# A change to a kernel

A Trainium2 kernel in raw Bass. Each change is traced through the code before it is run; then its result is given, and at the end why.

## The inputs

From the reference program:

~~~python
D_MODEL = 1024
BATCH = 1
SEQ = 256
DEPTH = 2
CTX_LEN = 256
GRID_W = 64
HEAD_DIM = 64
ROPE_THETA = 10000.0
QBLK = 128
EPS = 1e-6
A_HEADS = (D_MODEL // 2) // HEAD_DIM
A_KV_HEADS = A_HEADS // 4
A_WIDTH = A_HEADS * HEAD_DIM
B_WIDTH = D_MODEL - A_WIDTH
CONV_WIDTH = 31
AB_IN = A_WIDTH + 2 * A_KV_HEADS * HEAD_DIM + 2 * B_WIDTH
C_HEADS = (D_MODEL // 2) // HEAD_DIM
C_KV_HEADS = C_HEADS // 4
C_WIDTH = C_HEADS * HEAD_DIM
WINDOW = 128
D_WIDTH = D_MODEL - C_WIDTH
POOL_SIZES = (2, 4, 8, 16)
POOL_GROUP_WIDTH = D_WIDTH // len(POOL_SIZES)
CD_IN = C_WIDTH + 2 * C_KV_HEADS * HEAD_DIM + D_WIDTH
N_EXPERT_GROUPS = 4
EXPERTS_PER_GROUP = 8
N_EXPERTS = N_EXPERT_GROUPS * EXPERTS_PER_GROUP
TOP_K_INNER = 2
D_EXPERT = D_MODEL // 2
MOE_BLOCK = 128
HGRN_WIDTH = D_MODEL // 2
HGRN_HEAD_DIM = 128
HGRN_HEADS = HGRN_WIDTH // HGRN_HEAD_DIM
HGRN_CHUNK = 64
HGRN_PROJ = 4 * HGRN_WIDTH
RWKV_WIDTH = D_MODEL // 2
RWKV_HEAD_DIM = 64
RWKV_DECAY_LORA = 64
ATTN_HEADS = 8
def setup_inputs(seed=0):
    out = dict(first_inputs(seed))
    for name, value in second_inputs(seed + 1).items():
        if name != "x":
            out[name + "_2"] = value
    return out
def setup_inputs(seed=0):
    import zlib
    import numpy as np
    out = dict(_drawn_inputs(seed))
    spreads = {}
    factors = {'ln1_g': 5.782,
     'q_norm_a': 8.0,
     'k_norm_a': 8.0,
     'conv_b': 4.134,
     'conv_ln_g': 4.976,
     'conv_ln_b': 5.574,
     'q_norm_c': 8.0,
     'k_norm_c': 8.0,
     'sink_c': 8.0,
     'pool_scale': 7.378,
     'rt_grp_b': 23.633,
     'rt_exp_b': 17.955,
     'hgrn_lb_2': 10.117,
     'hgrn_onorm_2': 16.802,
     'rwkv_w2_2': 39.844,
     'rwkv_a2_2': 4.577,
     'rwkv_kk_2': 200.0,
     'rwkv_ka_2': 3.124,
     'rwkv_ln_w_2': 18.529,
     'rwkv_ln_b_2': 49.417,
     'q_norm_2': 42.744,
     'k_norm_2': 48.271,
     'ple_norm_2': 27.156,
     'ln2_g': 3.194,
     'mlp_norm_2': 3.914,
     'rwkv_rk_2': 3.243}
    for name, (base, spread) in spreads.items():
        noise = np.random.default_rng([zlib.crc32(name.encode()), seed]).standard_normal(out[name].shape)
        drawn = base * np.exp(spread * noise) if base else spread * noise
        out[name] = jnp.asarray(drawn.astype(out[name].dtype))
    for name, factor in factors.items():
        out[name] = (out[name] * factor).astype(out[name].dtype)
    return out
~~~

## The kernel

This version passes the check below. Parts that the changes do not touch are left out, as marked.

~~~python
from contextlib import ExitStack
import numpy as np
import concourse.bass as bass
from concourse import mybir
P = 128
F32 = mybir.dt.float32
I32 = mybir.dt.int32
ALU = mybir.AluOpType
ACT = mybir.ActivationFunctionType
AX = mybir.AxisListType
D = 1024
KC = D // P
SEQ = 256
NX = SEQ // P
FFN = 4 * D
NEXP, NGRP = 32, 4
EPG = NEXP // NGRP
DE = D // 2
HALF = D // 2
HC = HALF // P
TAPS = 31
HD = 64
CH = 16
NCH = P // CH
EPS = 1e-6
LN_EPS = 64e-5
BIG = 1e30
LOW = -87.0
PANEL = 4096
HEAD2 = 128
PLE = 256
def pack(entries):
    at, off = {}, 0
    for name, width in entries:
# ... lines 35 to 37 left out
CONSTS, NCONST = pack([
# ... lines 39 to 41 left out
    ("eye_pair", 64), ("eps", 1), ("expert", NEXP), ("group", NEXP), ("token", 4), ("rowsel", 2 * P),
])
TABLES, NTABLE = pack([("band", NX * 512), ("pool", NX * 4 * SEQ), ("causal", NX * SEQ)])
COLS, NCOL = pack([
    ("ln1_0", KC), ("ln1_1", KC), ("ln2_0", KC), ("ln2_1", KC), ("cond", 2 * KC),
    ("conv_w", HC * TAPS), ("conv_b", HC), ("conv_g", HC), ("conv_lb", HC), ("pool_scale", HC),
# ... lines 48 to 50 left out
ROWS, NROW = pack([
    ("qa", HD), ("ka", HD), ("qc", HD), ("kc", HD), ("q2", HEAD2), ("k2", HEAD2), ("sink", 8),
    ("rtb_0", NGRP + NEXP), ("rtb_1", NGRP + NEXP),
])
class Signal:
    def __init__(self, sem):
        self.sem, self.sent, self.seen = sem, 0, {}
    def wait(self, eng, n=1):
        self.seen[eng.engine] = self.seen.get(eng.engine, 0) + n
        eng.wait_ge(self.sem, self.seen[eng.engine])
class Steps:
    def __init__(self, eng, order):
        self.eng, self.order = eng, order
    def __call__(self, ins, signal=None):
        s = signal or self.order
        ins.then_inc(s.sem, 1)
        s.sent += 1
        self.eng.wait_ge(s.sem, s.sent)
class Banks:
    def __init__(self, banks, full, freed):
        self.banks, self.full, self.freed = banks, full, freed
        self.filling = self.taking = 0
    def claim(self, pe):
        n = self.filling
        self.filling += 1
        if n >= len(self.banks):
            pe.wait_ge(self.freed.sem, n - len(self.banks) + 1)
        return self.banks[n % len(self.banks)]
# ... lines 79 to 81 left out
    def take(self, eng):
        n = self.taking
        self.taking += 1
        eng.wait_ge(self.full.sem, n + 1)
        return self.banks[n % len(self.banks)]
def build_program(nc, d):
    with ExitStack() as ctx:
        def signal(name):
            return Signal(ctx.enter_context(nc.semaphore(name)))
# ... lines 91 to 98 left out
        bigi = ctx.enter_context(nc.sbuf_tensor("bigi", [P, 24], I32))
        zeros_i = ctx.enter_context(nc.sbuf_tensor("zeros_i", [P, P], I32))[:, :]
        ibuf = ctx.enter_context(nc.sbuf_tensor("ibuf", [P, 8], mybir.dt.uint32))[:, :]
        expert_ids = ctx.enter_context(nc.sbuf_tensor("expert_ids", [P, NEXP + 8], I32))[:, :]
        pool_passed = ctx.enter_context(nc.semaphore("pool_passed"))
        psum = [ctx.enter_context(nc.psum_tensor(f"bank{i}", [P, 512], F32)) for i in range(8)]
        def view(off, *dims, p0=0, p1=P):
# ... lines 106 to 108 left out
            if len(dims) > 1:
                ap = ap.rearrange(f"p ({' '.join(names)}) -> p {' '.join(names)}",
                                  **dict(zip(names[1:], dims[1:])))
            return ap
        class Space:
            def __init__(self, off, size):
                self.off, self.end = off, off + size
            def take(self, *dims):
                o = self.off
                self.off += int(np.prod(dims))
                assert self.off <= self.end, (self.off, self.end)
                return view(o, *dims)
# ... lines 121 to 125 left out
        def const(name, *dims):
            o, w = CONSTS[name]
            return view(CONST + o, *(dims or (w,)))
        def col(name, *dims):
            o, w = COLS[name]
            return view(CONST + NCONST + o, *(dims or (w,)))
# ... lines 132 to 134 left out
        x = view(X, 4, D)
        hT = view(HT, KC, 512)
        gates = view(GATES, 4, D)
        ident = const("ident")
        ones = const("ones")
        loaded = signal("params_loaded")
        panel_full = [signal(f"panel_full{i}") for i in range(6)]
        panel_used = signal("panel_used")
        dve_banks = Banks(psum[0:4], signal("dve_bank_full"), signal("dve_bank_freed"))
        act_banks = Banks(psum[4:7], signal("act_bank_full"), signal("act_bank_freed"))
        dve_to_pe = signal("dve_result_for_pe")
        dve_to_act = signal("dve_result_for_act")
        dve_to_pool = signal("dve_result_for_pool")
        dve_to_sp = signal("dve_result_for_sp")
# ... lines 149 to 154 stand in the diff
        stage_loaded = signal("stage_table_loaded")
        pe_done = signal("pe_loop_done")
        out_written = signal("out_written")
# ... lines 158 to 179 left out
        def load_table(name, *pairs):
            for dst, src in pairs:
                sp.dma_start(dst, src).then_inc(stage_loaded.sem, 16)
                stage_loaded.sent += 16
            stage_at[name] = stage_loaded.sent
# ... lines 185 to 193 left out
        pe, dve, act, pool, sp = nc.tensor, nc.vector, nc.scalar, nc.gpsimd, nc.sync
        V = Steps(dve, signal("dve_order"))
        A = Steps(act, signal("act_order"))
        G = Steps(pool, signal("pool_order"))
        def tell(steps, sig):
            steps.eng.sem_inc(sig.sem, 1)
            sig.sent += 1
        def bcast(ap, *dims):
            return ap.broadcast_to([ap.shape[0], *dims])
        def mid(ap, n):
            return ap.unsqueeze(1).broadcast_to([ap.shape[0], n, ap.shape[1]])
        def last(ap, n):
            return ap.unsqueeze(len(ap.shape)).broadcast_to([*ap.shape, n])
        def mm(out, lhsT, rhs, start, stop):
            return pe.matmul(out, lhsT, rhs, start=start, stop=stop, skip_group_check=True)
        def stt(out, in0, scalar, in1, op0=ALU.mult, op1=ALU.add):
            return dve.scalar_tensor_tensor(out=out, in0=in0, scalar=scalar, in1=in1, op0=op0, op1=op1)
        def product(bank, cols, pairs, banks):
            for i, (w, m) in enumerate(pairs):
                ins = mm(bank, w, m, i == 0, i == len(pairs) - 1)
            return ins
        def full(banks, ins):
            ins.then_inc(banks.full.sem, 1)
        def used(ins_panel):
            pass
        def load_stage():
            def sp_part():
                items = [(const_sb, d["consts"]), (col_sb, d["cols"]), (row_sb, d["rows"]),
                         (x[:, 0:2, :], d["ctx"].rearrange("a (t p) n -> p (a t) n", p=P)),
                         (x[:, 2:4, :], d["x"].rearrange("a (t p) n -> p (a t) n", p=P))]
                for dst, src in items:
                    sp.dma_start(dst, src).then_inc(loaded.sem, 16)
                loaded.sent = 16 * len(items)
# ... lines 227 to 230 left out
        def mod_stage(i):
            work = Space(WORK, WORK1)
            mod_row, mod_b = work.take(6 * D), work.take(6 * D)
            cond = small[:, 96:96 + 2 * KC].rearrange("p (c r) -> p c r", r=2)
            raw = col("cond", KC, 2)
# ... lines 236 to 241 stand in the diff
                load_table(f"mod_b{i}", (mod_b[0:2, :], d["mod_b"][i]))
                for n in first[6:]:
# ... lines 244 to 248 left out
            def dve_part():
# ... lines 250 to 258 left out
                for k, at in enumerate((8, 32)):
                    V(stt(norm_a[:, k], mod_col[:, at:at + KC, :], 1.0,
                          last(col(f"ln{k + 1}_{i}"), 2), ALU.add, ALU.mult))
# ... lines 262 to 265 left out
            def pe_part():
                if i == 0:
                    act_to_pe.wait(pe)
                for n in first:
# ... lines 270 to 280 left out
                for g in range(4):
                    at = (2 if g < 2 else 5) * D
                    for h in range(2):
                        b = dve_banks.claim(pe)
                        r = g % 2
                        full(dve_banks, mm(b[:, :], const("rowsel", 2, P)[0:2, r, :],
# ... lines 287 to 290 left out
        def pe_used(n):
            b = psum[7]
            mm(b[0:2, 0:2], ident[0:2, 0:2], ident[0:2, 0:2], True, True).then_inc(panel_used.sem, 1)
            panel_used.sent += 1
            assert panel_used.sent == n + 1
        def norm_stage(tiles, gain, shift=None, first_tile=0):
            ssq, rstd = small[:, 0:4], small[:, 4:8]
            junk = view(WORK + WORK1 - 3072, D)
            xn = view(WORK + WORK1 - 2048, 2, D)
# ... lines 300 to 302 left out
            def dve_part():
                tell(V, dve_to_act)
                for k, t in enumerate(tiles):
                    act_to_dve.wait(dve)
# ... lines 307 to 322 left out
            def act_part():
                dve_to_act.wait(act)
                for k, t in enumerate(tiles):
                    m = slice(k, k + 1)
                    A(act.activation(junk, x[:, t, :], ACT.Square, accum_out=ssq[:, m]))
                    A(act.activation(rstd[:, m], ssq[:, m], ACT.Ln, bias=const("eps"), scale=1.0 / D))
                    A(act.activation(rstd[:, m], rstd[:, m], ACT.Exp, scale=-0.5))
                    tell(A, act_to_dve)
                for k, t in enumerate(tiles):
# ... lines 332 to 339 left out
            def pe_part():
                act_at[0] = act_banks.filling
                for k, t in enumerate(tiles):
                    dve_to_pe.wait(pe)
                    for h, banks in enumerate((dve_banks, act_banks)):
                        b = banks.claim(pe)
# ... lines 346 to 348 left out
                        full(banks, ins)
# ... lines 350 to 352 left out
        def rows_of_panel(n, tiles, width, lhs, banks=None):
            banks = banks or dve_banks
            w = open_panel(pe, n)
            kc = w.shape[1]
            for t in tiles:
                b = banks.claim(pe)
                for c in range(kc):
                    ins = mm(b[:, 0:width], lhs(c, t), w[:, c, :], c == 0, c == kc - 1)
                full(banks, ins)
            pe_used(n)
        def cols_of_panel(n, nblocks, ntok, off=0, banks=None):
            banks = banks or dve_banks
            w = open_panel(pe, n)
            for j in range(nblocks):
                b = banks.claim(pe)
                for c in range(KC):
                    ins = mm(b[:, 0:ntok], w[:, c, P * j:P * j + P], hT[:, c, off:off + ntok], c == 0, c == KC - 1)
                full(banks, ins)
# ... lines 371 to 373 left out
        def exp_of(act_out, act_in, scale=1.0, func=ACT.Exp):
            dve_to_act.wait(act)
            A(act.activation(act_out, act_in, func, scale=scale))
            tell(A, act_to_dve)
        def ask_act():
            tell(V, dve_to_act)
            act_to_dve.wait(dve)
# ... lines 381 to 391 left out
        def attention(units, hd, q_of, k_of, v_of, o_of, scale, mask_of, sink_of, buf):
# ... lines 393 to 408 left out
            def pe_part():
                for n in range(min(2, N)):
                    scores(n)
                for n, (h, t, nk) in enumerate(units):
# ... lines 413 to 424 left out
            def highest(n):
# ... lines 426 to 428 left out
                b = act_banks.banks[at % len(act_banks.banks)]
# ... lines 430 to 441 left out
                tell(V, dve_to_act)
# ... lines 443 to 450 left out
            def dve_part():
                for n in range(min(2, N)):
                    highest(n)
                for n, (h, t, nk) in enumerate(units):
                    act_to_dve.wait(dve)
# ... lines 456 to 464 left out
            def act_part():
                for n, (h, t, nk) in enumerate(units):
                    k = slice(n % 4, n % 4 + 1)
                    dve_to_act.wait(act)
# ... lines 469 to 480 left out
                    tell(A, act_to_dve)
# ... lines 482 to 486 left out
        def head_norm_rope(src, heads, gain_of, cos, sin, hd, tmp, rope=True):
# ... lines 488 to 490 left out
            sq = tmp[:, 0:n * hd].rearrange("p (h e) -> p h e", e=hd)
            ss = small[:, 16:16 + n]
            V(dve.tensor_tensor(sq, v, v, ALU.mult))
            V(dve.tensor_reduce(ss, sq, AX.X, ALU.add))
# ... lines 495 to 497 left out
        def gain_rope(steps, src, v, ss, gain_of, cos, sin, hd, tmp, rope):
# ... lines 499 to 502 left out
            for a, b_, g in gain_of:
                times(src[:, a:b_, :], src[:, a:b_, :], mid(g, b_ - a))
# ... lines 505 to 510 left out
            c, s = mid(cos, n), mid(sin, n)
# ... lines 512 to 517 left out
        def norm_act(n):
            ss = small[:, 16:16 + n]
            dve_to_act.wait(act)
            A(act.activation(ss, ss, ACT.Ln))
            A(act.activation(ss, ss, ACT.Exp, scale=-0.5))
            tell(A, act_to_dve)
# ... lines 524 to 528 left out
        def transposed_pe(src, tiles, heads):
            for h in heads:
                b = dve_banks.claim(pe)
                for k, t in enumerate(tiles):
# ... lines 533 to 538 stand in the diff
            qkv = work.take(4, 12, HD)
            pad = TAPS // 2
            cpad = work.take(HC, 2, SEQ + 2 * pad)
            acc = work.take(HC, 512)
            sq = work.take(HC, 512)
            e = work.take(2, 512)
            w = d["w_in_ab"][0]
            ps = [add_panel(krows(w, 768 + 512 * k, 1280 + 512 * k), KC, 512) for k in range(2)]
# ... lines 547 to 552 stand in the diff
            def pe_part():
                value, gate = open_panel(pe, ps[0]), open_panel(pe, ps[1])
                for j in range(HC):
                    for w_, banks in ((value, dve_banks), (gate, act_banks)):
                        b = banks.claim(pe)
                        for c in range(KC):
                            ins = mm(b[:, :], w_[:, c, P * j:P * j + P], hT[:, c, :], c == 0, c == KC - 1)
                        full(banks, ins)
# ... lines 561 to 564 left out
                for src in (acc, sq):
# ... lines 566 to 568 left out
                        ins = mm(b[:, :], ones, src[:, j, :], j == 0, j == HC - 1)
                    full(dve_banks, ins)
            def dve_part():
# ... lines 572 to 593 stand in the diff
                V(dve.tensor_tensor(sq, acc, acc, ALU.mult))
                tell(V, dve_to_pe)
                b = dve_banks.take(dve)
                V(dve.tensor_scalar(e[:, 0, :], b[:, :], 1.0 / HALF, EPS, ALU.mult, ALU.add), dve_banks.freed)
                ask_act()
# ... lines 599 to 605 stand in the diff
                    b = act_banks.take(act)
                    if j >= 2:
# ... lines 608 to 613 stand in the diff
                for t in range(4):
                    b = act_banks.take(act)
                    A(act.activation(qkv[:, t, 8:12, :].rearrange("p h e -> p (h e)"), b[:, 0:256], ACT.Copy), act_banks.freed)
                for t in range(4):
# ... lines 618 to 622 left out
                    A(act.activation(ss, ss, ACT.Ln, bias=const("eps"), scale=1.0 / HD))
                    A(act.activation(ss, ss, ACT.Exp, scale=-0.5))
                    tell(A, act_to_pool)
                for _ in range(2):
                    dve_to_act.wait(act)
                rsqrt_act(e[:, 0, :])
                for j in range(HC):
                    dve_to_act.wait(act)
# ... lines 631 to 637 stand in the diff
                              [(0, 8, row("qa")), (8, 10, row("ka"))], const("cos", 4, 32)[:, t],
                              const("sin", 4, 32)[:, t], HD, view(HT + 1024, 1024), t >= 2)
                tell(G, pool_to_pe)
            return dict(sp=sp_part, pe=pe_part, dve=dve_part, act=act_part, pool=pool_part), bT
        def attention_stage(i, w, w_out, other_T, tiles_q, names, windowed):
# ... lines 643 to 655 left out
            cos, sin = const("cos", 4, 32), const("sin", 4, 32)
# ... lines 657 to 728 left out
        def pool_stage():
# ... lines 730 to 756 left out
            def dve_part():
# ... lines 758 to 764 left out
                for g in range(4):
                    b = dve_banks.take(dve)
# ... lines 767 to 775 stand in the diff
            rt_w = work.take(KC, NR)
            logit = work.take(nt, NR)
            gpad, gtop = work.take(nt, 8), work.take(nt, 8)
            etop = work.take(nt, 8)
            picks = work.take(nt, 2)
            gidx = work.take(nt)
            one_hot = work.take(2, nt, NEXP)
            both = work.take(nt, NEXP)
            place = work.take(nt, NEXP + 0)
            prod = work.take(2, nt, NEXP)
            pos, slot, over = work.take(2, nt), work.take(2, nt), work.take(2, nt)
            gsum, ratio, wt = work.take(nt), work.take(nt), work.take(2, nt)
            counts, extra, ends, starts = (work.take(NEXP) for _ in range(4))
            past = work.take(extra_max, NEXP)
            experts_f, nb_f, tmp1 = work.take(NEXP + 8), work.take(1), work.take(1)
            over_base = work.take(2, nt)
            xg, xgT = work.take(2, D), work.take(2, KC, P)
            hid, hidT = work.take(2, DE), work.take(2, DE // P, P)
            ex, y = work.take(2, DE), work.take(2, D)
            h_row = view(work.off - 9216, nt, D)
            yg = view(work.off - 9216, 4, D)
            comb = view(work.off - 9216 + 4096, D)
            NB = 16
            experts_i = expert_ids[:, 0:blocks_max]
            slot_i, token_i = bigi[:, 0:2 * nt], bigi[:, 8:12]
            list_i = [bigi[:, 12 + s:13 + s] for s in range(2)]
# ... lines 802 to 808 stand in the diff
            def sem(name):
                return ctx.enter_context(nc.semaphore(f"moe{i}_{name}"))
# ... lines 811 to 813 left out
            lists_ready, h_written, y_back = sem("lists_ready"), sem("h_written"), sem("y_back")
            xT_ps, xT_sb = sem("xT_in_psum"), sem("xT_in_sbuf")
# ... lines 816 to 822 stand in the diff
            wbuf = [[view(RING + (3 * s + k) * PANEL, *((KC, DE) if k < 2 else (DE // P, D))) for k in range(3)]
                    for s in range(2)]
            def n_blocks(eng):
                more = eng.value_load(bigi[0:1, NB:NB + 1], min_val=0, max_val=extra_max)
                return eng.snap(more + NEXP, min_val=NEXP, max_val=blocks_max)
            def sp_part():
                dve_to_sp.wait(sp)
                load_table(f"router{i}", (rt_w, krows(d["rt_w"][i])))
                for b in range(2):
                    for k, w in enumerate((wg, wu, wd)):
# ... lines 833 to 841 left out
                with sp.Fori(2, nb, 2) as b:
                    for s in range(2):
                        e = sp.value_load(expert_ids[0:1, bass.ds((b + s).with_bounds(min_val=0, max_val=blocks_max - 1), 1)],
                                          min_val=0, max_val=NEXP - 1)
                        for k, (w, free) in enumerate(((wg, g_ps), (wu, u_ps), (wd, d_ps))):
# ... lines 847 to 852 stand in the diff
                pool.dma_start(lists.rearrange("(p a) o -> p (a o)", p=P), zeros_i[:, 0:blocks_max]).then_inc(lists_ready, 16)
                pool.wait_ge(lists_ready, 16)
                dve_to_pool.wait(pool)
                for k in range(nt):
                    for j in range(2):
                        c = j * nt + k
                        pool.indirect_dma_start(out=lists, out_offset=bass.IndirectOffsetOnAxis(ap=slot_i[:, c:c + 1], axis=0),
# ... lines 860 to 865 stand in the diff
                    if free is not None:
                        pool.wait_ge(xT_ps, free)
# ... lines 868 to 878 left out
                with pool.Fori(2, nb, 2) as b:
                    for s in range(2):
                        fetch((b + s).with_bounds(min_val=2, max_val=blocks_max - 1), s, b + s - 1)
                act_to_pool.wait(pool)
                for k in range(nt):
                    if k >= 2:
                        dve_to_pool.wait(pool)
                    for j in range(2):
                        c = j * nt + k
                        pool.indirect_dma_start(out=yg[:, 2 * (k % 2) + j, :], out_offset=None, in_=results,
                                                in_offset=bass.IndirectOffsetOnAxis(ap=slot_i[:, c:c + 1], axis=0))\
                            .then_inc(y_back, 16)
                    pool.wait_ge(y_back, 32 * (k + 1))
                    tell(G, pool_to_dve)
            def pe_part():
                dve_banks.settled(pe)
                table_in(pe, f"router{i}")
                for k in range(nt):
# ... lines 897 to 900 left out
                for k in range(nt):
# ... lines 902 to 908 left out
                for k in range(nt):
                    for m in range(k + 1):
                        mm(b[:, NEXP * k:NEXP * k + NEXP], const("before") if m == k else ones, both[:, m, :],
                           m == 0, m == k)
                for k in range(nt):
                    ins = mm(b[:, NEXP * nt:NEXP * nt + NEXP], ones, both[:, k, :], k == 0, k == nt - 1)
# ... lines 915 to 965 left out
                whole(nb - 1, 1, False)
                hidT_of(nb - 1, 1)
# ... lines 968 to 975 stand in the diff
                    V(dve.tensor_tensor(logit[:, k, :], b[:, 0:NR], row(f"rtb_{i}"), ALU.add), dve_banks.freed)
                V(dve.memset(gpad, -BIG))
                V(dve.tensor_copy(gpad[:, :, 0:NGRP], logit[:, :, 0:NGRP]))
                for k in range(nt):
# ... lines 980 to 986 left out
                V(dve.tensor_tensor(both, mid(const("group"), nt), last(gidx, NEXP), ALU.is_equal))
                V(dve.tensor_scalar(both, both, 1.0, BIG, ALU.subtract, ALU.mult))
                V(dve.tensor_tensor(both, both, logit[:, :, NGRP:NR], ALU.add))
                for k in range(nt):
# ... lines 991 to 993 left out
                for j in range(2):
                    V(dve.tensor_tensor(one_hot[:, j], mid(const("expert"), nt), last(picks[:, :, j], NEXP), ALU.is_equal))
# ... lines 996 to 1002 left out
                for k in range(nt):
# ... lines 1004 to 1009 left out
                for j in range(2):
                    V(dve.tensor_tensor(prod[:, j], one_hot[:, j],
                                        b[:, 0:NEXP * nt].rearrange("p (k e) -> p k e", e=NEXP), ALU.mult))
                V(dve.tensor_copy(counts, b[:, NEXP * nt:NEXP * nt + NEXP]), dve_banks.freed)
                V(dve.tensor_scalar(extra, counts, float(P), None, ALU.is_gt))
                for m in range(2, nt):
                    V(stt(extra, counts, float(P * m), extra, ALU.is_gt, ALU.add))
                V(dve.tensor_tensor_scan(ends, ones[:, 0:NEXP], extra, 0.0, ALU.mult, ALU.add))
# ... lines 1018 to 1020 left out
                for j in range(2):
                    V(dve.tensor_tensor(prod[:, j], one_hot[:, j], mid(starts, nt), ALU.mult))
                    V(dve.tensor_reduce(over_base[:, j], prod[:, j], AX.X, ALU.add))
                    V(dve.tensor_tensor(over_base[:, j], over_base[:, j], picks[:, :, j], ALU.subtract))
                    V(stt(slot[:, j], picks[:, :, j], float(P), pos[:, j]))
                V(dve.tensor_scalar(over_base, over_base, float(P), float((NEXP - 1) * P), ALU.mult, ALU.add))
# ... lines 1027 to 1034 stand in the diff
                V(dve.tensor_scalar(experts_f[:, NEXP:blocks_max], experts_f[:, NEXP:blocks_max], float(NEXP - 1), None, ALU.min))
                V(dve.tensor_copy(experts_i, experts_f[:, 0:blocks_max]))
                V(dve.memset(nb_f, 0.0))
                for m in range(nt):
                    V(dve.tensor_scalar(tmp1, ends[:, NEXP - 1:NEXP], float(2 * m), 2.0, ALU.is_gt, ALU.mult))
                    V(dve.tensor_tensor(nb_f, nb_f, tmp1, ALU.add))
                V(dve.tensor_copy(bigi[:, NB:NB + 1], nb_f))
                tell(V, dve_to_pool)
                tell(V, dve_to_sp)
                tell(V, dve_to_pe)
                tell(V, dve_to_act)
# ... lines 1046 to 1084 left out
                for k in range(nt):
                    pool_to_dve.wait(dve)
# ... lines 1087 to 1089 left out
                    if k + 2 < nt:
                        tell(V, dve_to_pool)
# ... lines 1092 to 1104 stand in the diff
                    if reuse:
                        act.wait_ge(hid_sb, b - 1)
                    act.activation(ex[:, s, :], psum[0][:, :], ACT.Silu).then_inc(e_sb, 1)
                def results_out(b, s, reuse=True):
# ... lines 1109 to 1114 left out
                    act.dma_start(results.rearrange("(b p) n -> b p n", p=P)[bass.ds(b, 1)].rearrange("b p n -> (b p) n"),
                                  y[:, s, :]).then_inc(y_out[s], 16)
                def bound(b):
                    return b.with_bounds(min_val=0, max_val=blocks_max - 1)
# ... lines 1119 to 1130 left out
                results_out(bound(nb - 1), 1)
                for s in range(2):
# ... lines 1133 to 1138 stand in the diff
        AD_RAW = X + 1088
        WORK2 = (2 * PANEL, WORK + WORK1 - 2 * PANEL)
# ... lines 1141 to 1143 left out
        def rsqrt_act(v):
            dve_to_act.wait(act)
            A(act.activation(v, v, ACT.Ln))
            A(act.activation(v, v, ACT.Exp, scale=-0.5))
            tell(A, act_to_dve)
# ... lines 1149 to 1160 left out
        def hgrn_stage(oT):
# ... lines 1162 to 1176 left out
            assert work.off <= RWKV_U
# ... lines 1178 to 1185 left out
            def pe_part():
# ... lines 1187 to 1189 left out
                for k, n in enumerate(rwkv_ps):
                    cols_of_panel(n, 4 if k < 3 else 2, SEQ, banks=act_banks)
                dve_to_pe.wait(pe)
                def scores(n):
                    h, B = units[n]
                    tok = slice(P * B, P * B + P)
                    bank = dve_banks.claim(pe)
                    mm(bank[:, 0:P], k_t[:, h, tok], q_t[:, h, tok], True, True)
                    full(dve_banks, pe.transpose(bank[:, P:2 * P], k_bar[:, h, tok], ident))
                scores(0)
                for n, (h, B) in enumerate(units):
                    vt = v_tok[:, B, P * h:P * h + P]
                    dve_to_pe.wait(pe)
                    for k in range(2):
                        bank = dve_banks.claim(pe)
                        full(dve_banks, mm(bank[:, :], k_tok[:, n % 2, :],
# ... lines 1206 to 1210 left out
                    bank = dve_banks.claim(pe)
                    ins = mm(bank[:, 0:P], vt, sc[:, n % 2, :], True, False)
                    for c in range(NCH):
                        if B or c:
                            ins = mm(bank[:, CH * c:CH * c + CH], S[:, c, :],
# ... lines 1216 to 1218 left out
            def dve_part():
# ... lines 1220 to 1227 left out
                lb = col("lb", 3, HC)
                V(dve.tensor_tensor(lb1, lb[:, 0], lb[:, 1], ALU.max))
                V(dve.tensor_tensor(lb1, lb1, lb[:, 2], ALU.max))
                V(dve.tensor_tensor(lb3, lb, mid(lb1, 3), ALU.subtract))
# ... lines 1232 to 1243 left out
                for j in range(HC):
                    V(dve.tensor_tensor_scan(b[:, j, :], const("restart"), lf[:, j, :], 0.0, ALU.mult, ALU.add))
# ... lines 1246 to 1251 left out
                tell(V, dve_to_act)
                for dst, src in ((k_t, f), (q_t, q), (q_e, q), (k_bar, f)):
                    act_to_dve.wait(dve)
# ... lines 1255 to 1258 left out
                def scores_in(n):
                    h, B = units[n]
                    vt = v_tok[:, B, P * h:P * h + P]
                    V(dve.tensor_tensor(v_exp[:, n % 2], mid(vt, NCH), last(const("chunk_of"), P), ALU.mult))
                    bk = dve_banks.take(dve)
                    V(dve.tensor_tensor(sc[:, n % 2, :], bk[:, 0:P], const("chunk_upto_st"), ALU.mult))
# ... lines 1265 to 1267 left out
                for n, (h, B) in enumerate(units):
# ... lines 1269 to 1289 left out
                for h in range(HC):
                    V(stt(oT[:, h, :], oT[:, h, :], col("onorm")[:, h:h + 1], gate[:, h, :], ALU.mult, ALU.mult))
            def act_part():
                def rwkv_rows(first, end):
                    for j in range(first, end):
# ... lines 1295 to 1301 left out
                dve_to_act.wait(act)
                for dst, src, sign in ((k_t, q_t, -1.0), (q_t, q_t, 1.0), (q_e, b, 1.0), (k_bar, k_bar, 1.0)):
                    A(act.activation(dst, src, ACT.Exp, scale=sign))
                    tell(A, act_to_dve)
# ... lines 1306 to 1308 left out
            def pool_part():
                act_to_pool.wait(pool)
                G(pool.tensor_tensor(step[:, :, 1:SEQ], ur[:, :, 0:SEQ - 1], ur[:, :, 1:SEQ], ALU.subtract))
                G(pool.tensor_scalar(step[:, :, 0:1], ur[:, :, 0:1], -1.0, None, ALU.mult))
                G(pool.tensor_tensor(step, step, last(col("mu"), SEQ), ALU.mult))
                G(pool.tensor_tensor(ur, ur, step, ALU.add))
                G(pool.tensor_copy(view(AD_RAW, SEQ), ur[:, 12, :]))
                tell(G, pool_to_act)
                tell(G, pool_to_dve)
            return dict(sp=sp_part, pe=pe_part, dve=dve_part, act=act_part, pool=pool_part)
        def rwkv_stage(obT):
# ... lines 1320 to 1328 left out
            assert work.off <= RWKV_U
# ... lines 1330 to 1359 left out
            def pe_part():
                act_at[0] = act_banks.filling
                table_in(pe, "lora")
                column_sums_pe(const("pair_ones"), e4[:, 0])
                act_to_pe.wait(pe)
                for kind in range(3):
                    for j in range(2):
                        bank = dve_banks.claim(pe)
                        for m in range(2):
                            jj = 2 * j + m
                            c = slice(P * jj, P * jj + P)
                            lhs, rhs = ((lora[0:64, c], ur[0:64, 12, :]), (lora[64:P, c], ur[64:P, 12, :]),
                                        (lora_g[:, c], ur[:, 13, :]))[kind]
                            if kind == 1:
                                rhs = ad_raw[64:P, :]
                            ins = mm(bank[:, SEQ * m:SEQ * m + SEQ], lhs, rhs, True, True)
                        full(dve_banks, ins)
                column_sums_pe(const("pair_ones"), e4[:, 0])
                dve_to_pe.wait(pe)
                for B in range(NX):
                    for src in (kappa, key_end, beta_end, v):
                        bank = dve_banks.claim(pe)
                        for m in range(HC):
                            ins = pe.transpose(bank[:, P * m:P * m + P], src[:, m, P * B:P * B + P], ident)
                        full(dve_banks, ins)
                    for o in range(2):
                        heads = range(o, 8, 2)
                        for left, right in ((beta, kappa), (kappa, beta), (key, kappa), (beta, r_e), (key, r_e)):
                            bank = dve_banks.claim(pe)
                            for q, h in enumerate(heads):
                                ins = mm(bank[:, P * q:P * q + P], head(left, h, B), head(right, h, B), True, True)
                            full(dve_banks, ins)
                        dve_banks.settled(pe)
                        bank = dve_banks.claim(pe)
# ... lines 1394 to 1396 left out
                        for j in range(4):
# ... lines 1398 to 1406 left out
                            for f in todo:
                                bank = dve_banks.claim(pe)
# ... lines 1409 to 1413 left out
                            bank = dve_banks.claim(pe)
# ... lines 1415 to 1418 left out
                        for q, h in enumerate(heads):
# ... lines 1420 to 1423 left out
                            bank = act_banks.claim(pe)
                            mm(bank[0:64, :], eye(h), flat(DI[:, h // 2])[base:base + 64, :], True, False)
                            full(act_banks, mm(bank[0:64, :], Z[:, h, 0:64], flat(sp3[:, 0]), False, True))
                            bank = act_banks.claim(pe)
# ... lines 1428 to 1432 left out
                    for c in range(NCH):
                        dve_banks.settled(pe)
                        bank = dve_banks.claim(pe)
# ... lines 1436 to 1438 left out
                    for o in range(2):
                        heads = range(o, 8, 2)
                        bank = dve_banks.claim(pe)
# ... lines 1442 to 1446 left out
                        bank = dve_banks.claim(pe)
# ... lines 1448 to 1457 left out
            def dve_part():
                tell(V, dve_to_sp)
                pool_to_dve.wait(dve)
# ... lines 1461 to 1476 left out
                act_to_dve.wait(dve)
                tell(V, dve_to_act)
                V(dve.tensor_tensor(kk, kk, e4[:, 1], ALU.mult))
                act_to_dve.wait(dve)
# ... lines 1481 to 1494 left out
                act_to_dve.wait(dve)
# ... lines 1496 to 1498 left out
                for dst, src, n in ((beta, kk, 1), (key, k2, 1), (r_e, ra, 2), (beta_end, kk, 3), (key_end, k2, 3)):
                    if n > at:
                        act_to_dve.wait(dve)
# ... lines 1502 to 1566 left out
            def act_part():
# ... lines 1568 to 1571 left out
                dve_to_act.wait(act)
# ... lines 1573 to 1577 left out
                dve_to_act.wait(act)
# ... lines 1579 to 1603 left out
        def mlp_stage(l):
# ... lines 1605 to 1612 left out
            def pe_part():
# ... lines 1614 to 1617 left out
                banks = [dve_banks.claim(pe) for _ in places]
# ... lines 1619 to 1634 left out
        def ple_stage(l):
# ... lines 1636 to 1639 left out
            sq = work.take(D)
# ... lines 1641 to 1672 left out
            def dve_part():
# ... lines 1674 to 1691 left out
                for h in range(2):
                    for t in range(NX):
                        c = slice(512 * h, 512 * h + 512)
                        act_to_dve.wait(dve)
# ... lines 1696 to 1879 left out
def layout(v):
    def dcol(a):
        return a.reshape(-1, P).T
    cols = {
# ... lines 1884 to 1925 left out
~~~

## The check

Each version is built for the chip and then run in the instruction-level simulator with its race detector on. The run must end, and the outputs must be finite and agree with the reference within bounds. A version can fail by a data race, a semaphore race, a deadlock, NaN or inf, wrong values, a read of memory that it has not written, or a refusal by the build. The simulator fills memory that was never written with NaN and refuses most reads of bytes that still belong to an earlier tile.

## Change 1, to the kernel above

~~~diff
--- before.py
+++ after.py
@@ -149,6 +149,8 @@
         act_to_dve = signal("act_result_for_dve")
         act_to_pe = signal("act_result_for_pe")
         act_to_pool = signal("act_result_for_pool")
+        act_to_sp = signal("act_result_for_sp")
+        results_zeroed = signal("results_zeroed")
         pool_to_dve = signal("pool_result_for_dve")
         pool_to_pe = signal("pool_result_for_pe")
         pool_to_act = signal("pool_result_for_act")
@@ -236,6 +238,8 @@
             first = [add_panel(krows(d["mod_w"][i], 512 * n, 512 * n + 512), KC, 512) for n in range(12)]
             def sp_part():
                 for n in first[:6]:
+                    if i and n == first[2]:
+                        sp.wait_ge(*rows_back[0])
                     load_panel(n)
                 if i:
                     stage_in_dve(sp)
@@ -533,6 +537,9 @@
                     s = src(h, t)
                     ins = pe.transpose(b[0:s.shape[1], P * k:P * k + P], s, ident)
                 full(dve_banks, ins)
+        extra_of_layer = (8, 4)
+        results_of_layer = [nc.dram_tensor(f"results{i}", [(NEXP + m) * P, D], F32, kind="Internal").ap()
+                            for i, m in enumerate(extra_of_layer)]
         def conv_stage():
             work = Space(WORK, WORK1)
             bT = work.take(HC, 512)
@@ -547,6 +554,7 @@
             pq = [add_panel(krows(w, 0, 512), KC, 512), add_panel(krows(w, 512, 768), KC, 256)]
             cw = col("conv_w", HC, TAPS)
             head_ss = small[:, 48:88]
+            zero = work.take(256)
             def sp_part():
                 for n in ps + pq:
                     load_panel(n)
@@ -572,22 +580,27 @@
                 V(dve.memset(cpad, 0.0))
                 for j in range(HC):
                     act_to_dve.wait(dve)
+                    if j == 0:
+                        V(dve.memset(zero, 0.0))
+                        tell(V, dve_to_act)
                     b = dve_banks.take(dve)
                     V(dve.tensor_tensor(cpad[:, j, :, pad:pad + SEQ], b[:, :].rearrange("p (s t) -> p s t", s=2),
                                         e[:, j % 2].rearrange("p (s t) -> p s t", s=2), ALU.mult), dve_banks.freed)
                     tell(V, dve_to_act)
+                tell(V, dve_to_pool)
                 for k in range(TAPS):
-                    for j in range(HC):
+                    for j in range(HC - 1):
                         src = cpad[:, j, :, k:k + SEQ]
                         o = acc[:, j, :].rearrange("p (s t) -> p s t", s=2)
                         if k == 0:
                             ins = dve.tensor_scalar(o, src, cw[:, j, 0:1], col("conv_b")[:, j:j + 1], ALU.mult, ALU.add)
                         else:
-                            dve.wait_ge(V.order.sem, V.order.sent - HC + 1)
+                            dve.wait_ge(V.order.sem, V.order.sent - HC + 2)
                             ins = stt(o, src, cw[:, j, k:k + 1], o)
                         ins.then_inc(V.order.sem, 1)
                         V.order.sent += 1
                 dve.wait_ge(V.order.sem, V.order.sent)
+                pool_to_dve.wait(dve)
                 tell(V, dve_to_pe)
                 b = dve_banks.take(dve)
                 V(stt(acc, mid(b[:, :], HC), -1.0 / HALF, acc), dve_banks.freed)
@@ -599,7 +612,7 @@
                 for j in range(HC):
                     V(dve.tensor_tensor(acc[:, j, :], acc[:, j, :], e[:, 0, :], ALU.mult))
                     tell(V, dve_to_act)
-                for j in range(HC):
+                for j in range(HC + 1):
                     act_to_dve.wait(dve)
             def act_part():
                 for j in range(HC):
@@ -608,6 +621,14 @@
                         dve_to_act.wait(act)
                     A(act.activation(e[:, j % 2], b[:, :], ACT.Sigmoid), act_banks.freed)
                     tell(A, act_to_dve)
+                    if j == 0:
+                        dve_to_act.wait(act)
+                        for res, more in zip(results_of_layer, extra_of_layer):
+                            for h in range(D // 256):
+                                act.dma_start(res[NEXP * P:(NEXP + more) * P, 256 * h:256 * h + 256]
+                                              .rearrange("(m p) n -> p m n", p=P), mid(zero, more))\
+                                    .then_inc(results_zeroed.sem, 16)
+                                results_zeroed.sent += 16
                 for t in range(4):
                     b = act_banks.take(act)
                     A(act.activation(qkv[:, t, 0:8, :].rearrange("p h e -> p (h e)"), b[:, :], ACT.Copy), act_banks.freed)
@@ -631,7 +652,17 @@
                     A(act.activation(bT[:, j, :], acc[:, j, :], ACT.Silu, bias=col("conv_lb")[:, j:j + 1],
                                      scale=col("conv_g")[:, j:j + 1]))
                     tell(A, act_to_dve)
+                act.wait_ge(results_zeroed.sem, results_zeroed.sent)
+                tell(A, act_to_dve)
             def pool_part():
+                dve_to_pool.wait(pool)
+                j = HC - 1
+                o = acc[:, j, :].rearrange("p (s t) -> p s t", s=2)
+                G(pool.tensor_scalar(o, cpad[:, j, :, 0:SEQ], cw[:, j, 0:1], col("conv_b")[:, j:j + 1], ALU.mult, ALU.add))
+                for k in range(1, TAPS):
+                    G(pool.scalar_tensor_tensor(out=o, in0=cpad[:, j, :, k:k + SEQ], scalar=cw[:, j, k:k + 1], in1=o,
+                                                op0=ALU.mult, op1=ALU.add))
+                tell(G, pool_to_dve)
                 for t in range(4):
                     act_to_pool.wait(pool)
                     gain_rope(G, qkv[:, t], qkv[:, t, 0:10, :], head_ss[:, 10 * t:10 * t + 10],
@@ -767,9 +798,11 @@
                     V(dve.tensor_scalar(yT[:, g, :], b[:, 0:SEQ], col("pool_scale")[:, g:g + 1], None, ALU.mult),
                       dve_banks.freed)
             return dict(sp=sp_part, pe=pe_part, dve=dve_part), yT
+        rows_back = {}
         def moe_stage(i, tiles):
             nt, t0 = len(tiles), tiles[0]
             extra_max = 2 * nt
+            assert extra_max == extra_of_layer[i]
             blocks_max = NEXP + extra_max
             NR = NGRP + NEXP
             work = Space(WORK, WORK1)
@@ -802,7 +835,7 @@
             index_u = ibuf
             lists = nc.dram_tensor(f"lists{i}", [blocks_max * P, 1], I32, kind="Internal").ap()
             h_dram = nc.dram_tensor(f"h_rows{i}", [nt * P, D], F32, kind="Internal").ap()
-            results = nc.dram_tensor(f"results{i}", [blocks_max * P, D], F32, kind="Internal").ap()
+            results = results_of_layer[i]
             owners = dict(slot_owner)
             ring["next"], ring["moe"] = 0, i + 1
             slot_owner.clear()
@@ -816,7 +849,6 @@
             g_ps, u_ps = sem("gate_in_psum"), sem("up_in_psum")
             e_sb, hid_sb = sem("silu_ready"), sem("hid_ready")
             h_ps, hT_sb, d_ps, y_sb = sem("hidT_in_psum"), sem("hidT_in_sbuf"), sem("down_in_psum"), sem("y_in_sbuf")
-            zeroed = sem("results_zeroed")
             wg = d["ex_gate"][i].rearrange("e (c p) n -> e p c n", p=P)
             wu = d["ex_up"][i].rearrange("e (c p) n -> e p c n", p=P)
             wd = d["ex_down"][i].rearrange("e (c p) n -> e p c n", p=P)
@@ -847,6 +879,9 @@
                             sp.wait_ge(free, b + s - 1)
                             sp.dma_start(wbuf[s][k], w[bass.ds(e, 1)].rearrange("e p c n -> (e p) c n"))\
                                 .then_inc(w_full[3 * s + k], 16)
+                act_to_sp.wait(sp)
+                if i:
+                    sp.wait_ge(y_back, 32 * nt)
             def pool_part():
                 if i == 0:
                     G(pool.memset(zeros_i, 0))
@@ -860,6 +895,7 @@
                                                 in_=token_i[:, k:k + 1], in_offset=None).then_inc(lists_ready, 16)
                 pool.wait_ge(lists_ready, 16 * (1 + 2 * nt))
                 pool.wait_ge(h_written, 16)
+                dve_to_pool.wait(pool)
                 nb = n_blocks(pool)
                 lists_b = lists.rearrange("(b p) o -> b p o", p=P)
                 def fetch(b, s, free):
@@ -968,8 +1004,6 @@
                 down(nb - 1, 1)
                 mm(psum[7][0:2, 0:2], ident[0:2, 0:2], ident[0:2, 0:2], True, True).then_inc(pe_done.sem, 1)
             def dve_part():
-                V(dve.memset(y[:, 0, :], 0.0))
-                tell(V, dve_to_act)
                 tell(V, dve_to_sp)
                 for k in range(nt):
                     b = dve_banks.take(dve)
@@ -1027,8 +1061,9 @@
                 V(dve.tensor_scalar(over, pos, float(P), None, ALU.is_ge))
                 V(dve.tensor_tensor(over, over, over_base, ALU.mult))
                 V(dve.tensor_tensor(slot, slot, over, ALU.add))
+                V(dve.tensor_copy(token_i, const("token")))
                 V(dve.tensor_copy(slot_i, slot.rearrange("p a b -> p (a b)")))
-                V(dve.tensor_copy(token_i, const("token")))
+                tell(V, dve_to_pool)
                 V(dve.tensor_tensor(past, mid(ends, extra_max), last(const("expert")[:, 0:extra_max], NEXP), ALU.is_le))
                 V(dve.tensor_copy(experts_f[:, 0:NEXP], const("expert")))
                 V(dve.tensor_reduce(experts_f[:, NEXP:NEXP + extra_max], past, AX.X, ALU.add))
@@ -1092,13 +1127,9 @@
                     V(dve.tensor_tensor(comb, comb, gates[:, 2 + t // 2, :], ALU.mult))
                     V(dve.tensor_tensor(x[:, t, :], x[:, t, :], comb, ALU.add))
             def act_part():
-                dve_to_act.wait(act)
-                for m in range(extra_max):
-                    act.dma_start(results[(NEXP + m) * P:(NEXP + m + 1) * P, :], y[:, 0, :]).then_inc(zeroed, 16)
                 exp_of(gpad, gpad)
                 exp_of(ratio, ratio)
                 dve_to_act.wait(act)
-                act.wait_ge(zeroed, 16 * extra_max)
                 nb = n_blocks(act)
                 def silus(b, s, reuse=True):
                     act.wait_ge(g_ps, b + 1)
@@ -1133,6 +1164,8 @@
                     act.wait_ge(y_out[s], nb * 8)
                 A(act.activation(small[:, 120:121], ident[:, 0:1], ACT.Copy))
                 tell(A, act_to_pool)
+                tell(A, act_to_sp)
+            rows_back[i] = (y_back, 32 * nt)
             return dict(sp=sp_part, pe=pe_part, dve=dve_part, act=act_part, pool=pool_part)
         T2 = (2, 3)
         RWKV_U = 2 * PANEL + 2048 + 18432
~~~

### Trace

1. Hunks in order.
   - Signals `act_to_sp` and `results_zeroed` are added.
   - `mod_stage`: for `i` = 1, SP waits on `rows_back[0]` before `first[2]`.
   - `extra_of_layer` and `results_of_layer` are created ahead of `conv_stage`.
   - `conv_stage`: `zero` is 256 floats. DVE memsets it at j = 0, does three tap chains instead of four, adds a `dve_to_pool` tell and a `pool_to_dve` wait, and ends with `HC + 1` waits.
   - Conv act: a wait at j = 0, eight zeroing DMAs, a final wait and tell. Conv pool: chain j = 3.
   - `moe_stage`: `rows_back`, an assert, `results` taken from the list, `zeroed` removed, SP waits at the end, one more pool wait, DVE memset and tell removed, `token_i`/`slot_i` copies reordered with an early tell, act wait and DMAs removed, an act tell to SP.

2. Shapes of the moved DRAM tensors. Layer 0 has `nt` = 4, since the combine and gather handle four tiles, so `extra_max` = 8. Layer 1 uses the tiles `(2, 3)`, so `extra_max` = 4. These match `(8, 4)`, if the unprinted calls pass those tiles. Row counts are (32+8)*128 = 5120 and (32+4)*128 = 4608, equal to the old `blocks_max * P`. The old creation of `results{i}` is deleted, so no name appears twice.

3. Zeroing DMAs. For `more` = 8 the destination is rows 4096 to 5119, columns 256h to 256h+255, seen as [128, 8, 256]. The source `mid(zero, more)` is [128, 8, 256] with a zero step. The DMA engines page lets a source repeat, and no destination element is named twice. There are two layers times four column pieces, so eight DMAs and 128 increments. All share one semaphore, which that page warns about for intermediate thresholds. The only wait is for `results_zeroed.sent` = 128, the full total, so it closes.

4. Does the act/DVE handshake in conv still match? DVE sends on `dve_to_act`: zero (1), j = 0 (2), j = 1 (3), j = 2 (4), j = 3 (5). Act waits at j = 0 for 1, at j = 2 for 2, at j = 3 for 3. Reuse of `e[:, 0]` at j = 2 needs DVE's j = 0 product, which is send 2. Reuse of `e[:, 1]` at j = 3 needs send 3. The later `for _ in range(2): dve_to_act.wait(act)` takes 4 and 5, and `rsqrt_act` then takes the `ask_act` send. All counts pair.

5. Can j = 0 deadlock? Act issues the sigmoid, then `tell(A, act_to_dve)`, then waits. DVE passes its first `act_to_dve.wait`, memsets and tells without needing anything more from act. No cycle. The memset is awaited by `V` before the tell, so the DMAs read written bytes.

6. Could `zero` overlap the norm scratch near the end of WORK? The takes before it are 2048 + 3072 + 2288 + 2048 + 2048 + 1024 = 12528 floats, so it spans 12528 to 12784. Its memset follows the first sigmoid, which follows a PE product over `hT`, which follows the transposes of `xn`. That chain orders any such overlap. The limit WORK1 is in omitted lines; growth is 1 KiB, and the sum against it cannot be formed.

7. May a later stage overwrite `zero` while a DMA reads it? Act waits for all 128 before its last tell. DVE waits five times and act tells 4 + 1 times. DVE therefore leaves the stage after the reads have landed, and act does too. SP parts that use WORK gate on DVE through `stage_in_dve` in the printed `mod_stage`; the attention stage's gate is omitted.

8. DVE tap chains with three columns. Let S be the order count before k = 0. After k = 0, sent = S+3. At k = 1, j = 0 the wait is S+3-4+2 = S+1, exactly j = 0's k = 0 write. At k = 1, j = 1, sent = S+4 and the wait is S+2, its own predecessor. At k = 30, j = 2, three instructions back is again sent-2. The final full wait closes the last three.

9. Pool chain. `tell(V, dve_to_pool)` follows all four awaited `cpad` writes. Pool writes only `acc[:, 3]` and DVE only `acc[:, 0:3]`; `cpad` is read by both. Each pool step goes through `G`, so each reads its completed predecessor. Operands are SBUF fp32, with [P,1] scalars and no PSUM, which meets the rule that GpSimd cannot touch PSUM. The Trainium skill does not list `scalar_tensor_tensor` for GpSimd by name; nothing printed shows a refusal, so a small doubt remains. The port sharing between DVE and GpSimd with two SBUF inputs costs time only.

10. Who reads `acc[:, 3]` next? DVE does `pool_to_dve.wait(dve)` before `tell(V, dve_to_pe)`, and PE sums after that. Later `stt(acc, ...)` on DVE is also after it. One tell meets one wait in each direction. Pool waits on no tell from act directly before its chain. The four `act_to_pool` tells simply accumulate, in the order of their increments, until pool waits for them. `pool_to_pe` is sent after the whole rope work, so delaying pool does not expose `qkv`.

11. The MoE early tell. DVE awaits `token_i` and `slot_i`, then tells (first), and tells again after `bigi[:, NB:NB + 1]`. Pool's first wait precedes the scatters and its second precedes `n_blocks(pool)`. While scatters read columns 0:8 and 8:12 of `bigi`, DVE writes column 16, disjoint. `past`, `experts_f`, `experts_i`, `nb_f` and `tmp1` are not scatter operands. In the gather, waits for k = 2, 3 meet the tells for k = 0, 1, so the counts are now two plus two for layer 0 and two plus zero for layer 1.

12. Does removal of the `y` memset leave a hole? The DVE tell and the act wait at the stage start leave together, and `exp_of(gpad)` now meets the first `ask_act`-like tell. `y` itself is filled by act inside `results_out`, from the down product, before its DMA. The extra result rows were zeroed, and act awaited 128 in conv before any `results_out` on its queue. Pool's gather follows `act_to_pool`, after `y_out`, so zero writes, block writes and gather reads are ordered, for layer 1 as well.

13. SP waits. In MoE, `act_to_sp.wait(sp)` comes after the Fori that issues the last weights. Act's end depends on those weights but on no later SP work. For layer 1, `y_back` reaches 32*2 = 64 from four gathers. For `mod_stage(1)`, `rows_back[0]` is (`y_back`, 128), reached by eight gathers. Pool's gathers need DVE combines at k = 2, 3, which need only `pool_to_dve` and earlier `gates`; nothing printed there needs SP.

14. Is `rows_back[0]` filled when read? It is set in `moe_stage(0)`'s body, and the read is in the sp part of `mod_stage(1)`. `rows_back` is a name of `build_program`, set before the calls at its end, which are omitted; layer 1's modulation overwrites gates that layer 0's MoE still reads, so it belongs after it. The semaphore total is unchanged: two added, two `zeroed` removed.

15. Weighing. No fault follows from the printed lines. The riskiest new access is the pool write of `acc[:, 3]` beside DVE's chains, closed by `pool_to_dve.wait(dve)` before the tell to PE. Next is the DMA read of `zero`, closed by `act.wait_ge(results_zeroed.sem, results_zeroed.sent)` and the fifth DVE wait. Residual risk lies in the WORK limit, pool operand legality and omitted stage gates. The forecast is a pass.

Verdict before the run: it passes the check (chance of passing: 84 in 100).

### Result

The version was refused by the build.

~~~text
ValueError: I-11465: Engine Pool is invalid for TensorScalarPtr instruction. Must be DVE. A scalar_tensor_tensor runs only on the Vector engine (DVE), and the compiler refuses the program. Use nc.vector.scalar_tensor_tensor
  line 1957, in kernel: build_program(nc, d)
  line 1857, in build_program: @block.gpsimd
  line 1860, in _: stage.get("pool", lambda: None)()
  line 663, in pool_part: G(pool.scalar_tensor_tensor(out=o, in0=cpad[:, j, :, k:k + SEQ], scalar=cw[:, j, k:k + 1], in1=o,
~~~

## Trying a fix

Step 9 of the trace left this doubt open: the message refuses `scalar_tensor_tensor` on engine Pool, as a TensorScalarPtr instruction, at line 663 of `pool_part`. Each of the 30 later taps needs a separate multiply and add, with a scratch row. `sq[:, j, :]` is idle until DVE passes `pool_to_dve.wait(dve)`. No other printed Pool line makes this call.

~~~diff
--- before.py
+++ after.py
@@ -661,6 +661,7 @@
                 G(pool.tensor_scalar(o, cpad[:, j, :, 0:SEQ], cw[:, j, 0:1], col("conv_b")[:, j:j + 1], ALU.mult, ALU.add))
                 for k in range(1, TAPS):
-                    G(pool.scalar_tensor_tensor(out=o, in0=cpad[:, j, :, k:k + SEQ], scalar=cw[:, j, k:k + 1], in1=o,
-                                                op0=ALU.mult, op1=ALU.add))
+                    tap = sq[:, j, :].rearrange("p (s t) -> p s t", s=2)
+                    G(pool.tensor_scalar(tap, cpad[:, j, :, k:k + SEQ], cw[:, j, k:k + 1], None, ALU.mult))
+                    G(pool.tensor_tensor(o, o, tap, ALU.add))
                 tell(G, pool_to_dve)
                 for t in range(4):
~~~

The build reported the three-operand call and not the `tensor_scalar` with pointer scalars two lines above it, so the split forms should be accepted. `G` waits after each, which orders product, sum and reuse of the scratch. DVE writes `sq` only after `pool_to_dve`, and no space is added. The risks are a left-out use of `sq` and a fault elsewhere in the change that the refusal hid; a pass is the likelier outcome. Chance of passing: 80 in 100.

The patched version passed the check.

The run confirms that the build accepts the split multiply and add on Pool and that the whole change then passes; the patched version was not run on a chip. The patch cures the fault for the check. Chain `j = HC - 1` stays on Pool, at 60 waited instructions for 30, with no extra signal. That no left-out line uses `sq` meanwhile is borne out only as far as this run checks it. No other printed place needs mending.

## Why change 1 failed

The rule comes from the build: a `scalar_tensor_tensor` is accepted on the Vector engine alone, whatever the memory, dtype or shape of its operands. Before the change all four tap chains stood in `dve_part`: the first tap of each was a `dve.tensor_scalar`, and the later taps went through the helper `stt`, which is bound to `dve`. The refusal comes while the Pool stream is being written, so it says nothing for or against the order of the accesses.

On a chip. The build refuses this version, so no program exists and nothing reaches a chip.

The trace in hindsight. Step 9 reached the right instruction but went wrong in its weight: it wrote "nothing printed shows a refusal, so a small doubt remains". It had checked memory space, dtype and scalar shape, then treated the operation itself as available on Pool. Step 15 again listed "pool operand legality" as residual risk, yet forecast a pass.

The printed code gave a hint, though no proof. The helper `stt` is bound to `dve.scalar_tensor_tensor`, and no Pool line printed before the change uses that operation. `hgrn_stage` builds its Pool work from `tensor_tensor`, `tensor_scalar` and `tensor_copy`, and spells its multiply and add as two calls: `step` times `mu`, then `ur` plus `step`.

The recounts hold: 12528 floats before `zero`, 128 increments on `results_zeroed`, five sends on `dve_to_act` before the tap chains, and the tap wait that lands on `sent - 2`. The patched version passed with all of these lines unchanged, so no second fault showed.

To carry over. When a change moves an instruction from the Vector engine to Pool, check that the operation itself is accepted on Pool, apart from its operands. `scalar_tensor_tensor` is refused there, while the patched version builds the same step from `tensor_scalar` and `tensor_tensor`.
